# A change to a kernel

A Trainium2 kernel in Tile for eight cores. Each change is traced through the code before it is run; then its result is given, and at the end why.

## The inputs

From the reference program:

~~~python
D_MODEL = 1024
BATCH = 1
SEQ = 128
DEPTH = 4
DEC_BATCH = 1
DEC_SEQ = 512
PAST_LEN = 128
GRID_W = 64
N_MIXERS = 4
N_ATTN = (DEPTH + 3) // 4
N_SGU = (DEPTH + 2) // 4
N_SCONV = (DEPTH + 1) // 4
N_FOURIER = DEPTH // 4
N_HEADS = 16
N_KV_HEADS = 4
HEAD_DIM = 64
Q_PER_KV = N_HEADS // N_KV_HEADS
WINDOW = 128
BLOCK = 128
ROPE_THETA = 10000.0
SGU_CHUNK = 128
SGU_GROUPS = 8
SGU_GROUP_DIM = D_MODEL // SGU_GROUPS
FOURIER_GROUPS = 8
FOURIER_GROUP_DIM = D_MODEL // FOURIER_GROUPS
CONV_W = 3
D_FF = 2816
EPS = 1e-6
NEG_BIG = -1e30
kernel_name = 'hybrid_diffusion_prefix_step'
_drawn_inputs = setup_float32
def setup_float32(seed: int = 0) -> dict:
    key = jax.random.key(0)
    ks = jax.random.split(key, 32)
    D = D_MODEL
    qkv_out = (N_HEADS + 2 * N_KV_HEADS) * HEAD_DIM
    def nrm(k, shape, scale):
        return jax.random.normal(k, shape, jnp.float32) * scale
    return {
        'x_prompt': nrm(ks[0], (BATCH, SEQ, D), 1.0),
        'x_sample': nrm(ks[1], (DEC_BATCH, DEC_SEQ, D), 1.0),
        'cache_k': nrm(ks[2], (DEC_BATCH, N_ATTN, PAST_LEN, N_KV_HEADS, HEAD_DIM), 1.0),
        'cache_v': nrm(ks[3], (DEC_BATCH, N_ATTN, PAST_LEN, N_KV_HEADS, HEAD_DIM), 1.0),
        'c': nrm(ks[4], (DEC_BATCH, D), 1.0),
        'c_ctx': nrm(ks[5], (D,), 1.0),
        'ada_w': nrm(ks[6], (DEPTH, D, 6 * D), 0.5 * D ** -0.5),
        'ada_b': nrm(ks[7], (DEPTH, 6 * D), 0.02),
        'norm_mix_g': 1.0 + nrm(ks[8], (DEPTH, D), 0.02),
        'norm_ffn_g': 1.0 + nrm(ks[9], (DEPTH, D), 0.02),
        'final_g': 1.0 + nrm(ks[10], (D,), 0.02),
        'attn_wqkv': nrm(ks[11], (N_ATTN, D, qkv_out), D ** -0.5),
        'attn_wo': nrm(ks[12], (N_ATTN, N_HEADS * HEAD_DIM, D), (N_HEADS * HEAD_DIM) ** -0.5),
        'attn_sink': nrm(ks[13], (N_ATTN, N_HEADS), 0.5),
        'sgu_w_in': nrm(ks[14], (N_SGU, D, 2 * D), D ** -0.5),
        'sgu_ln_g': 1.0 + nrm(ks[15], (N_SGU, D), 0.02),
        'sgu_w_s': nrm(ks[16], (N_SGU, SGU_GROUPS, SGU_CHUNK, SGU_CHUNK), SGU_CHUNK ** -0.5),
        'sgu_b_s': 1.0 + nrm(ks[17], (N_SGU, SGU_GROUPS, SGU_CHUNK), 0.02),
        'sgu_w_out': nrm(ks[18], (N_SGU, D, D), D ** -0.5),
        'sc_w_in': nrm(ks[19], (N_SCONV, D, 3 * D), D ** -0.5),
        'sc_conv': nrm(ks[20], (N_SCONV, CONV_W, D), CONV_W ** -0.5),
        'sc_w_out': nrm(ks[21], (N_SCONV, D, D), D ** -0.5),
        'fn_w_out': nrm(ks[22], (N_FOURIER, D, D), D ** -0.5),
        'ffn_w_up': nrm(ks[23], (DEPTH, D, 2 * D_FF), D ** -0.5),
        'ffn_conv': nrm(ks[24], (DEPTH, CONV_W, 2 * D_FF), CONV_W ** -0.5),
        'ffn_w_down': nrm(ks[25], (DEPTH, D_FF, D), D_FF ** -0.5),
    }
def setup_float32(seed=0):
    import zlib
    import numpy as np
    out = dict(_drawn_inputs(seed))
    spreads = {}
    factors = {'cache_k': 3.572,
     'cache_v': 2.884,
     'norm_mix_g': 2.983,
     'norm_ffn_g': 4.581,
     'final_g': 8.268,
     'attn_sink': 64.0,
     'sgu_ln_g': 23.505,
     'sgu_b_s': 23.622}
    for name, (base, spread) in spreads.items():
        noise = np.random.default_rng([zlib.crc32(name.encode()), seed]).standard_normal(out[name].shape)
        drawn = base * np.exp(spread * noise) if base else spread * noise
        out[name] = __import__('jax').numpy.asarray(drawn.astype(out[name].dtype))
    for name, factor in factors.items():
        out[name] = (out[name] * factor).astype(out[name].dtype)
    return out
def setup_inputs():
    return {k: jnp.asarray(v).astype(jnp.bfloat16) for k, v in setup_float32(0).items()}
~~~

## The kernel

This version passes the check below. Parts that the changes do not touch are left out, as marked.

~~~python
import numpy as np
import ml_dtypes
import concourse.bass as bass
from concourse import mybir
AL = mybir.AluOpType
AF = mybir.ActivationFunctionType
BF = mybir.dt.bfloat16
F32 = mybir.dt.float32
AX = mybir.AxisListType
MESH = ("core_a", "core_b", "hbm")
GROUPS = [list(range(8))]
W = 644
EPS = 1e-6
def input_shard_spec():
    return {
        "x_prompt": (None, None, MESH),
        "x_sample": (None, None, MESH),
        "cache_k": (None, None, None, ("core_a", "core_b"), None),
        "cache_v": (None, None, None, ("core_a", "core_b"), None),
        "norm_mix_g": (None, MESH),
        "norm_ffn_g": (None, MESH),
        "final_g": (MESH,),
# ... lines 23 to 68 left out
def _col(j):
    return 1 if j == 0 else 131 + 128 * (j - 1)
def _cols(c, cut):
    return ((0, 130), (130, cut), (cut, W))[c]
def _toks(c, cut):
    return ((1, 129), (131, cut), (cut, 643))[c]
def _starts(lo, hi):
    n = -(-(hi - lo) // 128)
    return [lo + 128 * q for q in range(n - 1)] + [hi - 128]
PAD = (129, 130, 643)
TILES = ((0,), (1, 2), (3, 4))
class _Tile:
    def __init__(self, name, shape, dt, cls=None):
        self.name, self.shape, self.dt, self.cls = name, list(shape), dt, cls
        self.real, self.acc, self.uses, self.slot = None, [], 0, None
        self.ids = np.arange(int(np.prod(shape[1:]))).reshape(shape[1:])
        self.esz = 2 if dt == BF else 4
    def __getitem__(self, i):
        return _View(self, (0, self.shape[0]), self.ids, ())[i]
class _View:
    def __init__(self, tile, pr, ids, chain):
        self.tile, self.pr, self.ids, self.chain = tile, pr, ids, chain
    @property
    def shape(self):
        return [self.pr[1] - self.pr[0], *self.ids.shape]
    def __getitem__(self, i):
        if not isinstance(i, tuple):
            i = (i,)
        a, b, _ = i[0].indices(self.pr[1] - self.pr[0])
        return _View(self.tile, (self.pr[0] + a, self.pr[0] + b), self.ids[i[1:]], (*self.chain, ("i", i)))
    def rearrange(self, pat, **kw):
        ids = self.ids.reshape(-1)
        names = pat.split("->")[1].split()[1:]
        if all(n in kw for n in names):
            ids = self.ids.reshape([kw[n] for n in names])
        return _View(self.tile, self.pr, ids, (*self.chain, ("r", pat, kw)))
    def to_broadcast(self, shape):
        return _View(self.tile, self.pr, np.broadcast_to(self.ids, shape[1:]), (*self.chain, ("b", shape)))
# ... lines 107 to 124 left out
def _real(v):
    return v.real() if isinstance(v, _View) else v
class _Op:
    __slots__ = ("eng", "cost", "calls", "deps", "temps", "succ", "prio", "start", "end", "dma", "table", "n", "ins",
                 "paced", "left", "chunk", "cols", "alts", "stage")
class _Engine:
    def __init__(self, rec, eng, real):
        self._rec, self._eng, self._real = rec, eng, real
    def __getattr__(self, name):
        rec, eng, real = self._rec, self._eng, self._real
        def call(*args, **kw):
            outs = [args[0]] if args and "out" not in kw else [kw["out"]]
            if "accum_out" in kw:
                outs.append(kw["accum_out"])
            views = [v for v in (*args, *kw.values()) if isinstance(v, _View)]
            reads = [v for v in views if not any(v is o for o in outs)]
            if name == "matmul" and not kw["start"]:
                reads.append(outs[0])
            rec.add(eng, _cost(eng, name, outs, reads, kw), getattr(real, name), args, kw, outs, reads,
                    table=_TABLE.get(str(kw.get("func")).split(".")[-1]) if eng == "ACT" else None)
        return call
_TABLE = {"Silu": 1, "Gelu_apprx_tanh": 2, "Exp": 3}
def _n(v):
    return v.ids.size
def _cost(eng, name, outs, reads, kw):
    n = max([_n(outs[0])] + [_n(r) for r in reads])
    if eng == "PE":
        return max(25.0, _n(outs[0]) / 1.9)
    if eng == "DVE":
        vs = [v for v in (*outs, *reads) if _n(v) > 2]
        fast = all(v.tile.esz == 2 and v.tile.cls not in ("PS", "PU") for v in vs)
        if name == "scalar_tensor_tensor" or "reduce" in name:
            return 122 + n / 0.96
        if name == "tensor_tensor":
            return 65 + n / (1.92 if fast else 0.96)
        ptr = any(isinstance(kw.get(k), _View) for k in ("scalar1", "scalar2"))
        return (130 if ptr else 65) + n / (3.84 if fast else 0.96)
    if eng == "ACT":
        return 95 + n / 1.4 + 93 * sum(isinstance(kw.get(k), _View) for k in ("bias", "scale")) + (90 if "accum_out" in kw else 0)
    if kw.get("op") == AL.pow:
        return 500 + 80 * n
    return 110 + n * (2.0 if name == "tensor_tensor" else 1.0)
class _Rec:
    LAT = 125.0
    def __init__(self, nc, pool):
        self.nc, self.ops, self.group, self.pool_ = nc, [], None, pool
        self.chunk, self.stage, self.stages = 0, 0, 0
        self.pe = _Engine(self, "PE", nc.tensor)
        self.dve = _Engine(self, "DVE", nc.vector)
        self.act = _Engine(self, "ACT", nc.scalar)
        self.pool = _Engine(self, "POOL", nc.gpsimd)
    def tile(self, name, shape, dt):
        t = _Tile(name, shape, dt)
        t.real = self.pool_.tile(list(shape), dt, name=name)
        return t
    def of_chunk(self, pos):
        def wrap(f):
            def g(*a, **kw):
                was = self.chunk, self.stage
                self.stages += 1
                self.chunk, self.stage = a[pos], self.stages
                f(*a, **kw)
                self.chunk, self.stage = was
            return g
        return wrap
    def temp(self, cls, shape, dt):
        return _Tile(cls, shape, dt, cls)
    def add(self, eng, cost, fn, args, kw, outs, reads, table=None, dma=None, paced=False):
        if self.group is not None and eng == "PE":
            op = self.group
            if op.eng is None:
                op.eng, op.n = "PE", len(self.ops)
                self.ops.append(op)
            op.cost += cost
        else:
            op = self._new(eng, cost)
            op.n = len(self.ops)
            self.ops.append(op)
        op.dma, op.table, op.paced = dma, table, paced
        if eng == "PE":
            op.cols += max(60.0, _n(outs[0])) * (4 if outs[0].tile.cls and reads[0].tile.esz == 4 else 1)
        op.calls.append((fn, args, kw))
        for v, w in [(r, False) for r in reads] + [(o, True) for o in outs]:
            t = v.tile
            mask = np.zeros(t.ids.size, bool)
            mask[v.ids.reshape(-1)] = True
            p0, p1 = v.pr
            keep = []
            for a in t.acc:
                o2, w2, q0, q1, m2 = a
                if (w or w2) and o2 is not op and p0 < q1 and q0 < p1 and (mask & m2).any():
                    op.deps.add(o2)
                    if w and p0 <= q0 and p1 >= q1 and not (m2 & ~mask).any():
                        continue
                if o2 is op and w2 == w and (p0, p1) == (q0, q1):
                    mask |= m2
                    continue
                keep.append(a)
            keep.append((op, w, p0, p1, mask))
            t.acc = keep
            if t.cls and t not in op.temps:
                op.temps.append(t)
                t.uses += 1
        return op
    def either(self, *ways):
        ops, self.ops = self.ops, []
        alts, first = {}, None
        for eng, name, args, kw in ways:
            side = {"DVE": self.dve, "ACT": self.act, "POOL": self.pool}[eng]
            outs = [args[0]] if args and "out" not in kw else [kw["out"]]
            reads = [v for v in (*args, *kw.values()) if isinstance(v, _View) and v is not outs[0]]
            alts[eng] = (_cost(eng, name, outs, reads, kw), [(getattr(side._real, name), args, kw)])
            first = first or (eng, name, args, kw, outs, reads)
        self.ops = ops
        eng, name, args, kw, outs, reads = first
        op = self.add(eng, alts[eng][0], alts[eng][1][0][0], args, kw, outs, reads)
        op.alts = alts
        return op
    def _new(self, eng, cost):
        op = _Op()
        op.eng, op.cost, op.calls, op.deps, op.temps, op.succ = eng, cost, [], set(), [], []
        op.chunk, op.cols, op.alts, op.stage = self.chunk, 0.0, None, self.stage
        op.chunk, op.cols, op.alts, op.stage = self.chunk, 0.0, None, self.stage
        op.dma, op.table, op.ins, op.paced = None, None, None, False
        return op
    def __enter__(self):
        self.group = self._new(None, 0.0)
    def __exit__(self, *a):
        self.group = None
    def draw(self, slots, seed=None, jitter=0.0, lead=(0.0, 0.0, 0.0), recorded=0.0, slack=100.0, backlog=1.0, offs=None):
        ops = self.ops
        rng = np.random.default_rng(seed) if jitter else None
        for o in ops:
            o.succ, o.left = [], len(o.deps)
            o.start = None
        for o in ops:
            for d in o.deps:
                d.succ.append(o)
        for o in reversed(ops):
            span = o.cost + (o.dma[0] + o.dma[1] if o.dma else 0) + self.LAT
            if rng is not None:
                span *= 1 + jitter * rng.standard_normal()
            o.prio = span + max([s.prio for s in o.succ], default=0.0)
        for o in ops:
            o.prio += lead[o.chunk] - recorded * o.n + (offs[o.stage] if offs else 0.0)
        free = {c: [[0.0, i] for i in range(k)] for c, k in slots.items()}
        held, left = {}, {}
        clock = dict.fromkeys(("PE", "DVE", "ACT", "POOL", "SP"), 0.0)
        table, dma = None, 0.0
        TICK, HOT, COLD = 3413.0, 0.513, 0.834
        count = {}
        def pe_run(t, cols, n):
            while cols > 0:
                k = int(t // TICK)
                ns = HOT if count.get(k - 1, 0.0) >= 3100 else COLD
                room = max(1.0, ((k + 1) * TICK - t) / ns)
                c = min(cols, room)
                count[k] = count.get(k, 0.0) + c
                t += c * ns
                cols -= c
            return t
        ready = {e: [] for e in clock}
        for o in ops:
            if not o.left:
                for e in (o.alts or (o.eng,)):
                    ready[e].append((0.0, o))
        order = []
        while len(order) < len(ops):
            best = None
            for e, cand in ready.items():
                if not cand:
                    continue
                t0 = clock[e]
                ests = []
                for i, (r, o) in enumerate(cand):
                    s = max(r, t0)
                    if o.alts:
                        fin = {e2: max(r, clock[e2]) + w[0] + backlog * sum(q.cost for r2, q in ready[e2] if q is not o and r2 <= s and q.prio > o.prio and (not q.alts or q.eng == e2))
                               for e2, w in o.alts.items()}
                        if min(fin.values()) + slack < fin[e]:
                            continue
                    if o.paced:
                        s = max(s, dma - o.dma[0])
                    ok = True
                    for t in o.temps:
                        if id(t) not in held:
                            f = free[t.cls]
                            if not f:
                                ok = False
                                break
                            s = max(s, min(f)[0])
                    if ok:
                        ests.append((s, i, o))
                if not ests:
                    continue
                lo = min(ests, key=lambda q: q[0])[0]
                win = 40.0 if e != "SP" else 0.0
                s, i, o = max((q for q in ests if q[0] <= lo + win), key=lambda q: q[2].prio - (1283 if q[2].table and q[2].table != table else 0))
                if best is None or s < best[0]:
                    best = (s, i, o, e)
            if best is None:
                raise RuntimeError("no place for any temporary: " + str({c: len(f) for c, f in free.items()}))
            s, i, o, e = best
            if o.alts:
                for e2 in o.alts:
                    ready[e2] = [q for q in ready[e2] if q[1] is not o]
                o.eng = e
                o.cost, o.calls = o.alts[e]
            else:
                ready[e].pop(i)
            cost = o.cost
            if o.eng == "PE":
                cost = pe_run(s, o.cols, len(o.calls)) - s
            if o.table and o.table != table:
                cost += 1283
                table = o.table
            o.start, o.end = s, s + cost
            clock[o.eng] = o.end
            done = o.end
            if o.dma:
                lead, dur, tail = o.dma[0], o.dma[1], o.dma[2]
                begin = max(dma, s + lead)
                dma = begin + dur
                done = o.end = begin + dur + tail
            for t in o.temps:
                if id(t) not in held:
                    f = free[t.cls]
                    b = min(f)
                    f.remove(b)
                    held[id(t)], left[id(t)] = b[1], t.uses
                    t.slot = b[1]
                left[id(t)] -= 1
                if not left[id(t)]:
                    free[t.cls].append([done + self.LAT, t.slot])
            for q in o.succ:
                q.left -= 1
                if not q.left:
                    r = max(d.end for d in q.deps) + self.LAT
                    for e2 in (q.alts or (q.eng,)):
                        ready[e2].append((r, q))
            order.append(o)
        self.total = max(o.end for o in ops)
        return order
    def snapshot(self, order):
        return [(o, o.start, o.end, [t.slot for t in o.temps]) for o in order]
    def emit(self, snap, places, tc, dep):
        import bisect
        for o, s, e, sl in snap:
            for t, k in zip(o.temps, sl):
                t.slot = k
                t.real = places[t.cls][k]
            o.start, o.end = s, e
        done = sorted(((o.end, o.n, o) for o, *_ in snap if o.eng != "SP"), key=lambda q: q[:2])
        ends = [q[0] for q in done]
        last = None
        for o, *_ in sorted(snap, key=lambda q: q[1]):
            for fn, args, kw in o.calls:
                o.ins = fn(*[_real(a) for a in args], **{k: _real(v) for k, v in kw.items()})
            if o.paced and o.start > 3000:
                k = bisect.bisect_right(ends, o.start) - 1
                while k >= 0 and (done[k][2].ins is None or done[k][2].eng == "POOL"):
                    k -= 1
                if k >= 0 and done[k][2] is not last:
                    tc.add_manual_dep(o.ins.ins, done[k][2].ins.ins.name, dep, reason="prefetch pace")
def kernel(tc, ins, outs):
    nc = tc.nc
    P = 128
    ins = {k: v[tuple(slice(None) for _ in v.shape)] for k, v in ins.items()}
    outs = [v[tuple(slice(None) for _ in v.shape)] for v in outs]
    small_np, big_np, mine_np = _consts()
    mine_d = nc.inline_tensor(mine_np, name="c_mine")
    small_d = nc.inline_tensor(small_np, name="c_small")
    big_d = nc.inline_tensor(big_np, name="c_big")
    R = _Rec(nc, None)
    T, V, A, G = R.pe, R.dve, R.act, R.pool
    from contextlib import ExitStack
    with ExitStack() as ctx:
        wp = ctx.enter_context(tc.sbuf_pool(name="wp", bufs=1))
        pm = ctx.enter_context(tc.psum_pool(name="pm", bufs=1))
        R.pool_ = wp
        DEP = mybir.DependencyInfo(mybir.DependencyClass.Sync, mybir.DependencyReason.DATA)
        pid = nc.sync.partition_id()
        c128 = pid * 128
        def wt(shape, name, dt=BF):
            return R.tile(name, shape, dt)
        def load(dst, src, eng="SP", rate=None, lead=1300):
            run = dst.shape[-1] * dst.tile.esz
            if rate is None:
                rate = 332.0 if run >= 512 else 0.7 * run
            nbytes = (dst.shape[0] * _n(dst)) * dst.tile.esz
            R.add(eng, 60, nc.sync.dma_start if eng == "SP" else nc.scalar.dma_start, (), dict(out=dst, in_=src),
                  [dst], [], dma=(lead, max(60.0, nbytes / rate), 1500), paced=True)
        xrow = wt([P, 5, P], "xrow")
        load(xrow[:, 0], ins["x_prompt"][0])
# ... lines 419 to 445 left out
        def store(dst, src):
            R.add("SP", 60, nc.sync.dma_start, (), dict(out=dst, in_=src), [], [src], dma=(1300, src.shape[0] * _n(src) * 2 / (332.0 if src.shape[-1] >= 256 or len(src.shape) == 2 else 90.0), 500))
        def wdyn(dst, src, off, n):
            for k in (0, 4):
                load(dst[:, k:k + 4], src.rearrange("(k p) f -> p k f", p=P)[:, k:k + 4, bass.ds(off, n)])
        def wsq(dst, src):
            for k in (0, 4):
                load(dst[:, k:k + 4], src.rearrange("(k p) f -> p k f", p=P)[:, k:k + 4])
# ... lines 454 to 456 left out
        def load_ada(l, ii):
            for i in ii:
                wdyn(ada[l][:, :, i, :], ins["ada_w"][l], c128 + 1024 * i, 128)
        def load_ada_own(l):
            for k in range(8):
                load(ada[l][:, k].rearrange("p i f -> p (i f)"),
                     ins["ada_w"][l].rearrange("(k p) f -> p k f", p=P)[:, k, bass.ds(pid * 768, 768)])
        mine = wt([P, 96], "mine")
        load(mine[:], mine_d[bass.ds(pid * 96, 96)].partition_broadcast(P))
        def load_ffn(l):
            for k2 in range(0, 8, 2):
                for gu in range(2):
                    load(wup[l][:, k2:k2 + 2, gu, :],
                         ins["ffn_w_up"][l].rearrange("(k p) f -> p k f", p=P)[:, k2:k2 + 2, bass.ds(pid * 352 + 2816 * gu, 352)])
            for j in range(3):
                n = 128 if j < 2 else 96
                load(wdn[l][0:n, j, :], ins["ffn_w_down"][l][128 * j:128 * j + n])
# ... lines 474 to 519 left out
                wdyn(wsu[:], ins["sgu_w_in"][0], c128, 128)
                load(wsr[:], ins["sgu_w_s"][0, 0])
                load(bsb[:], ins["sgu_b_s"][0, 0].partition_broadcast(P))
            elif l == 2:
                for i in (2, 1, 0):
                    wdyn(wsc[:, :, i, :], ins["sc_w_in"][0], c128 + 1024 * i, 128)
            if l == 1:
                wsq(wso[:], ins["sgu_w_out"][0])
            elif l == 2:
                wsq(wsco[:], ins["sc_w_out"][0])
            else:
                wsq(wfn[:], ins["fn_w_out"][0])
            load_ffn(l)
        x = wt([P, W], "x", F32)
        hown = wt([P, W], "hown", BF)
        mid = wt([P, W], "mid", BF)
        rb = [wt([P, W], "rb%d" % i, BF) for i in range(2)]
        def pads(t, v):
            for sl in (t[:, 0:130:129], t[:, 130:644:513]):
                G.memset(sl, v)
        pads(hown, 0.0)
        pads(mid, 0.0)
        for r in rb:
            pads(r, -1.0)
        WIDTHS = (130, 258, 260)
        CH = "PAB"
        hh_ = [wt([P, 8, n], "h" + c, BF) for c, n in zip(CH, WIDTHS)]
        mm_ = [wt([P, 8, n], "m" + c, BF) for c, n in zip(CH, WIDTHS)]
        ds_ = [wt([P, 8, n], "ds" + c, BF) for c, n in zip(CH, WIDTHS)]
        dr_ = [wt([P, 8, n], "dr" + c, BF) for c, n in zip(CH, WIDTHS)]
        sa_ = [wt([P, 8, 4], "sa" + c, F32) for c in CH]
        so_ = [wt([P, 4], "so" + c, F32) for c in CH]
        rs_ = [wt([P, 4], "rs" + c, F32) for c in CH]
        sgo = [wt([P, 6], "sgo" + c, F32) for c in CH]
        sga = [wt([P, 8, 6], "sga" + c, F32) for c in CH]
        kvo = wt([P, P], "kvo", BF)
        kva = wt([P, 8, P], "kva", BF)
        kT = wt([P, W], "kT", BF)
        yo = kT[:, 0:640].rearrange("p (j f) -> p j f", j=5, f=P)
        ya = wt([P, 5, 8, P], "ya", BF)
        zt = [wt([P, W], "z%d" % t, BF) for t in range(6)]
        hid = wt([P, 3, W], "hid", BF)
        bi = wt([P, 6, 3], "bi", F32)
        ones_f = wt([P, P], "ones_f", F32)
        G.memset(ones_f[:], 1.0)
        mhalf = wt([P, 5], "mhalf", F32)
        G.memset(mhalf[:], -0.5)
        amo = wt([P, 6, 2], "amo", F32)
        ama = wt([P, 8, 12], "ama", F32)
        shared = [*hh_, *mm_, *dr_, *sa_, *sga, kva, ya, ama]
        cc = ctx.enter_context(tc.collective(replica_groups=GROUPS, shared_outs=[t.real[:] for t in shared], sems=90))
        sem_i = [0]
        def exch(dst, src, **kw):
            s = cc.sems[sem_i[0]]
            sem_i[0] += 1
            def go(d, m):
                inc = cc.remote_dma_broadcast_einops(d, m, remote_sem=s, **kw)
                cc.wait_inc(s, inc, acquire=[d])
            nbytes = _n(dst) * dst.tile.esz
            R.add("POOL", 60, go, (dst, src), {}, [dst], [src], dma=(500, max(34.0, nbytes / 2.81), 450))
        def gather(dst, src):
            exch(dst, src, repeat="R p f -> S p R f")
        def ps(dt=F32):
            return R.temp("PS", [P, 512], F32)
        def copy(out, in_, *more):
            R.either(("ACT", "copy", (out, in_), {}), ("DVE", "tensor_copy", (out, in_), {}), *[(e, "tensor_copy", (out, in_), {}) for e in more])
        def scaled(out, in_, g):
            R.either(("DVE", "tensor_scalar", (), dict(out=out, in0=in_, scalar1=g, scalar2=None, op0=AL.mult)),
                     ("ACT", "activation", (), dict(out=out, in_=in_, func=AF.Copy, scale=g)))
        def shifted(out, in_, g):
            R.either(("ACT", "activation", (), dict(out=out, in_=in_, func=AF.Identity, bias=g)),
                     ("DVE", "tensor_scalar", (), dict(out=out, in0=in_, scalar1=g, scalar2=None, op0=AL.add)))
        def sbtt(out, a, b, op):
            kw = dict(out=out, in0=a, in1=b, op=op)
            R.either(("DVE", "tensor_tensor", (), kw), ("POOL", "tensor_tensor", (), kw))
        def tT(n=520):
            return R.temp("T", [P, n], BF)
        def tF():
            return R.temp("F", [P, 512], F32)
        def tS(n=8):
            return R.temp("S", [P, n], F32)
        def tD():
            return R.temp("D", [P, P], BF)
        def tr(out, a, idn):
            T.matmul(out, a, idn, start=True, stop=True)
        ptr = ps()
        tr(ptr[:, 0:16], crow[:], ident[0:16, 0:16])
        csf = wt([P, 16], "csf", F32)
        A.activation(out=csf[:], in_=ptr[:, 0:16], func=AF.Silu)
        csil = wt([P, 4, 8], "csil")
        V.tensor_copy(csil[:, 0:2].rearrange("p c k -> p (c k)"), csf[:])
        V.tensor_tensor(out=csil[:, 2:4].rearrange("p c k -> p (c k)"), in0=csf[:], in1=csil[:, 0:2].rearrange("p c k -> p (c k)"), op=AL.subtract)
        for j in range(5):
            pt = ps()
            tr(pt[:, 0:128], xrow[:, j], ident)
            copy(x[:, _col(j):_col(j) + 128], pt[:, 0:128])
        pv = ps()
        tr(pv[:, 0:32], rows[:], ident[0:32, 0:32])
        vec = wt([P, 40], "vec", F32)
        V.tensor_copy(vec[:, 0:32], pv[:, 0:32])
        g32 = wt([P, 9], "g32", F32)
        V.tensor_scalar_mul(g32[:, 0:8], vec[:, 24:32], 32.0)
        pv2 = ps()
        tr(pv2[:, 0:32], rows2[:], ident[0:32, 0:32])
        V.tensor_copy(vec[:, 32:37], pv2[:, 0:5])
        V.tensor_scalar_mul(g32[:, 8:9], vec[:, 32:33], 32.0)
        nsink = wt([P, 2], "nsink", F32)
        V.tensor_scalar_mul(nsink[:], sinkb_bf[:], -8.0)
        sink8 = wt([P, 2], "sink8")
        V.tensor_scalar_mul(sink8[:], sinkb_bf[:], 8.0)
        oz = wt([P, 192], "oz")
        G.memset(oz[:, 0:64], 0.0)
        G.memset(oz[:, 128:192], 0.0)
        G.memset(oz[:, 64:128], 1.0)
        mods = wt([P, 4, 6, 2], "mods", F32)
        A1 = wt([P, 4, 2, 2], "A1", F32)
        cvw = wt([P, 6, 4, 3], "cvw", F32)
        nsw = wt([P, 6, 4], "nsw", F32)
        def conv_weights():
            pt = ps()
            tr(pt[:, 0:72], rowc[:], ident[0:72, 0:72])
            V.tensor_copy(cvw[:].rearrange("p a b c -> p (a b c)"), pt[:, 0:72])
            V.tensor_reduce(out=nsw[:].rearrange("p a b -> p (a b)"), in_=cvw[:].rearrange("p a b c -> p (a b) c"),
                                    axis=AX.X, op=AL.add, negate=True)
        def do_ada(l, ii):
            pa = R.temp("PS", [P, 6, 4], F32)
            for i in ii:
                with R:
                    for k in range(8):
                        T.matmul(pa[:, i, :], ada[l][:, k, i, :], csil[:, :, k], start=(k == 0), stop=(k == 7))
            lo, hi = min(ii), max(ii) + 1
            for cd in range(2):
                V.tensor_tensor(out=mods[:, l, lo:hi, cd], in0=pa[:, lo:hi, cd], in1=vec[:, 6 * l + lo:6 * l + hi], op=AL.add)
            V.tensor_tensor(out=mods[:, l, lo:hi, :], in0=mods[:, l, lo:hi, :], in1=pa[:, lo:hi, 2:4], op=AL.add)
            for i in ii:
                if i in (1, 4):
                    n = i // 3
                    V.tensor_scalar(out=A1[:, l, n, :], in0=mods[:, l, i, :], scalar1=1.0,
                                            scalar2=g32[:, 4 * n + l:4 * n + l + 1], op0=AL.add, op1=AL.mult)
        def do_ada_own(l):
            pa = R.temp("PS", [P, 6, 4], F32)
            for i in range(6):
                with R:
                    for k in range(8):
                        T.matmul(pa[:, i, :], ada[l][:, k, i, :], csil[:, :, k], start=(k == 0), stop=(k == 7))
            V.tensor_copy(amo[:], pa[:, :, 0:2])
            V.tensor_tensor(out=amo[:], in0=amo[:], in1=pa[:, :, 2:4], op=AL.add)
            gather(ama[:], amo[:].rearrange("p a b -> p (a b)"))
            pick = R.temp("E", [P, P], F32)
            V.tensor_tensor(out=pick[:, 0:96], in0=ama[:].rearrange("p a b -> p (a b)"), in1=mine[:], op=AL.mult)
            V.reduce_sum(mods[:, l], pick[:, 0:96].rearrange("p (t b c) -> p t c b", t=6, b=8, c=2), axis=AX.X)
            for cd in range(2):
                V.tensor_tensor(out=mods[:, l, :, cd], in0=mods[:, l, :, cd], in1=vec[:, 6 * l:6 * l + 6], op=AL.add)
            for n in range(2):
                V.tensor_scalar(out=A1[:, l, n, :], in0=mods[:, l, 1 + 3 * n, :], scalar1=1.0,
                                scalar2=g32[:, 4 * n + l:4 * n + l + 1], op0=AL.add, op1=AL.mult)
        def rms(c, nt):
            gather(sa_[c][:, :, 0:nt], so_[c][:, 0:nt])
            tot = tS(4)
            V.reduce_sum(tot[:, 0:nt], sa_[c][:, :, 0:nt].rearrange("p r t -> p t r"), axis=AX.X)
            G.tensor_tensor(out=rs_[c][:, 0:nt], in0=tot[:, 0:nt], in1=mhalf[:, 0:nt], op=AL.pow)
            return rs_[c]
        def stats(c, lo, hi):
            st = _starts(lo, hi)
            sq = tT(520)
            A.activation(out=sq[:, 0:hi - lo], in_=x[:, lo:hi], func=AF.Square)
            p1 = ps()
            with R:
                for q, s in enumerate(st):
                    T.matmul(p1[:, q:q + 1], sq[:, s - lo:s - lo + 128], ones[:, 0:1], start=True, stop=True)
            V.tensor_scalar_add(so_[c][:, 0:len(st)], p1[:, 0:len(st)], 128.0 * EPS)
            return st, rms(c, len(st))
        def spread(st, rs, fine=False):
            pb = ps()
            mats = []
            for q, s in enumerate(st):
                dg = R.temp("E", [P, P], F32) if fine else tD()
                scaled(dg[:], ident, rs[:, q:q + 1])
                mats.append((pb[:, s - st[0]:s - st[0] + 128], dg))
            with R:
                for o, dg in mats:
                    T.matmul(o, ones_f[:] if fine else ones, dg[:], start=True, stop=True)
            return pb
        @R.of_chunk(2)
        def norm_full(l, n, c, cut, send):
            (a, b), (lo, hi), cd = _cols(c, cut), _toks(c, cut), min(c, 1)
            if l == 0:
                st = _starts(lo, hi)
                for q, j in enumerate(TILES[c]):
                    sq = tD()
                    A.activation(out=sq[:], in_=xrow[:, j], func=AF.Square, accum_out=so_[c][:, q:q + 1])
                V.tensor_scalar_add(so_[c][:, 0:len(st)], so_[c][:, 0:len(st)], 128.0 * EPS)
                rs = rms(c, len(st))
            else:
                st, rs = stats(c, lo, hi)
            pb = spread(st, rs, fine=(l == 0))
# ... lines 716 to 719 left out
            if send:
                gather(hh_[c][:, :, 0:b - a], hown[:, a:b])
        @R.of_chunk(2)
        def norm_scaled(l, n, c, cut):
            (a, b), (lo, hi), cd = _cols(c, cut), _toks(c, cut), min(c, 1)
            pad = hown[:, 0:130:129] if c == 0 else hown[:, PAD[c]:PAD[c] + 1]
            G.tensor_copy(pad, mods[:, l, 3 * n, cd:cd + 1].to_broadcast([P, pad.shape[1]]))
            scaled(hown[:, lo:hi], x[:, lo:hi], A1[:, l, n, cd:cd + 1])
            gather(hh_[c][:, :, 0:b - a], hown[:, a:b])
            st, rs = stats(c, lo, hi)
            pb = spread(st, rs)
            copy(rb[(2 * l + n) % 2][:, lo:hi], pb[:, 0:hi - lo])
        def proj(lhs, h, n, lo=0, cls="PS"):
            t = R.temp(cls, [P, 512], F32)
            with R:
                for k in range(8):
                    m = lhs(k)
                    T.matmul(t[0:m.shape[-1], 0:n], m, h[:, k, lo:lo + n], start=(k == 0), stop=(k == 7))
            return t
        def add_x(t, off, lo, hi, g):
            V.scalar_tensor_tensor(out=x[:, lo:hi], in0=t[:, off:off + hi - lo], scalar=g, in1=x[:, lo:hi], op0=AL.mult, op1=AL.add)
        def conv(out, z, wv, lo, hi, bias=None, act0=False, pw=128):
            n = hi - lo
            t1 = tT(400)
            if bias is None:
                scaled(t1[0:pw, 0:n], z[0:pw, lo:hi], wv[1])
            else:
                R.either(("ACT", "activation", (), dict(out=t1[0:pw, 0:n], in_=z[0:pw, lo:hi], func=AF.Identity, scale=wv[1], bias=bias)),
                         ("DVE", "tensor_scalar", (), dict(out=t1[0:pw, 0:n], in0=z[0:pw, lo:hi], scalar1=wv[1], scalar2=bias, op0=AL.mult, op1=AL.add)))
            t2 = tT(400)
            if act0:
                t0 = tT(400)
                scaled(t0[0:pw, 0:n], z[0:pw, lo - 1:hi - 1], wv[0])
                sbtt(t2[0:pw, 0:n], t0[0:pw, 0:n], t1[0:pw, 0:n], AL.add)
            else:
                V.scalar_tensor_tensor(out=t2[0:pw, 0:n], in0=z[0:pw, lo - 1:hi - 1], scalar=wv[0], in1=t1[0:pw, 0:n], op0=AL.mult, op1=AL.add)
            V.scalar_tensor_tensor(out=out, in0=z[0:pw, lo + 1:hi + 1], scalar=wv[2], in1=t2[0:pw, 0:n], op0=AL.mult, op1=AL.add)
        def ffn_up(l, c, cut):
# ... lines 758 to 761 left out
            for step in range(6):
# ... lines 763 to 766 left out
                wd_ = 128 if j < 2 else 96
                u = proj(lambda k: wup[l][:, k, gu, 128 * j:128 * j + wd_], hh_[c], b - a, cls="PU")
                z = zt[t][0:wd_]
                V.tensor_tensor(out=z[:, a:b], in0=u[0:wd_, 0:b - a], in1=r[0:wd_, a:b], op=AL.mult)
# ... lines 771 to 780 left out
        def ffn_down(l, c, ca, cb):
            n = cb - ca
            for m in range(8):
                t = ps()
                with R:
                    for j in range(3):
                        kk = 128 if j < 2 else 96
                        T.matmul(t[:, 0:n], wdn[l][0:kk, j, m * 128:(m + 1) * 128], hid[0:kk, j, ca:cb],
                                 start=(j == 0), stop=(j == 2))
                copy(ds_[c][:, m, 0:n], t[:, 0:n])
            exch(dr_[c][:, :, 0:n], ds_[c][:, :, 0:n], rearrange="R p S f -> S p R f")
        def ffn_sum(l, c, ca, cb):
            n = cb - ca
            t = ps()
            with R:
                for r in range(8):
                    T.matmul(t[:, 0:n], ident, dr_[c][:, r, 0:n], start=(r == 0), stop=(r == 7))
            add_x(t, 0, ca, cb, mods[:, l, 5, min(c, 1):min(c, 1) + 1])
        do_ada(0, (1, 0))
        for c in (1, 2, 0):
# ... lines 801 to 810 left out
        def qkv(c):
            h, (a, b), (lo, hi) = hh_[c], _cols(c, 387), _toks(c, 387)
            m = hi - lo
            for dst, wm in ((kT, lambda k: wk[:, k].rearrange("p a b -> p (a b)")), (qT, lambda k: wq[:, k, :])):
                R.stages += 1
                R.stage = R.stages
                u = proj(wm, h, m, lo - a)
                if c == 0:
                    copy(dst[:, 1:129], u[:, 0:m])
                    continue
                raw = tT(400)
                copy(raw[:, 0:m], u[:, 0:m])
# ... lines 823 to 841 left out
        def attend(j):
# ... lines 843 to 849 left out
            for hh in range(2):
# ... lines 851 to 863 left out
                V.reduce_max(mx[:, 0:1], s[:, 0:nk], axis=AX.X)
                V.tensor_scalar(out=mx[:, 1:2], in0=mx[:, 0:1], scalar1=-1.0, scalar2=nsink[:, hh:hh + 1], op0=AL.mult, op1=AL.min)
                dg = tD()
                scaled(dg[:], ident, mx[:, 1:2])
                sT = ps()
                blocks = [kT[r0:r0 + 64, _col(t):_col(t) + 128] for t in kb] + ([ckT[r0:r0 + 64, :]] if j else [])
                with R:
                    for q, kk in enumerate(blocks):
                        T.matmul(sT[:, 128 * q:128 * q + 128], kk, qq, start=(q == 0), stop=False)
                    for q, t in enumerate(kb):
                        if t != j and j:
                            T.matmul(sT[:, 128 * q:128 * q + 128], ident, mnext if t < j else mprev, start=False, stop=False)
                    for q in range(len(blocks)):
# ... lines 877 to 885 left out
                with R:
                    for q, t in enumerate(vt):
                        T.matmul(po[:, 0:128], vz[:, t, vo:vo + 128], pts[:, 128 * q:128 * q + 128], start=(hh == 0 and q == 0), stop=False)
                    for q, t in enumerate(vt):
                        T.matmul(po[:, 128:256], oz[:, vo:vo + 128], pts[:, 128 * q:128 * q + 128], start=False, stop=False)
# ... lines 891 to 895 left out
        def send_mid(c, cut):
            a, b = _cols(c, cut)
            gather(mm_[c][:, :, 0:b - a], mid[:, a:b])
        wsT = wt([P, P], "wsT")
        bim = wt([P, 3, 3], "bim", F32)
# ... lines 901 to 903 left out
        def sgu_init():
            ptr = ps()
            tr(ptr[:, 0:128], wsr[:], ident)
            V.tensor_copy(wsT[:], ptr[:, 0:128])
        @R.of_chunk(0)
        def sgu_in(c):
            (a, b), (lo, hi) = _cols(c, 387), _toks(c, 387)
            h, r, cd, pc = hh_[c], rb[0], min(c, 1), PAD[c]
            if c < 2:
                pv_ = ps()
# ... lines 914 to 928 left out
            n2 = 2 * len(TILES[c])
            gather(sga[c][:, :, 0:n2], sgo[c][:, 0:n2])
            u = proj(lambda k: wsu[:, k, :], h, b - a, cls="PU")
            tu = tT(400)
            V.tensor_tensor(out=tu[:, 0:b - a], in0=u[:, 0:b - a], in1=r[:, a:b], op=AL.mult)
# ... lines 934 to 936 left out
        def sgu_mix(c):
            nt = len(TILES[c])
            st = tS(6)
            V.reduce_sum(st[:, 0:2 * nt], sga[c][:, :, 0:2 * nt].rearrange("p r t -> p t r"), axis=AX.X)
            V.tensor_scalar_mul(st[:, 0:2 * nt], st[:, 0:2 * nt], 1.0 / 1024)
            va = tS(8)
            V.tensor_tensor(out=va[:, 0:nt], in0=st[:, 0:2 * nt:2], in1=st[:, 0:2 * nt:2], op=AL.mult)
            V.tensor_tensor(out=va[:, 0:nt], in0=st[:, 1:2 * nt:2], in1=va[:, 0:nt], op=AL.subtract)
            V.tensor_scalar(out=va[:, 0:nt], in0=va[:, 0:nt], scalar1=0.0, scalar2=EPS, op0=AL.max, op1=AL.add)
            G.tensor_tensor(out=va[:, 4:4 + nt], in0=va[:, 0:nt], in1=mhalf[:, 0:nt], op=AL.pow)
            for q, j in enumerate(TILES[c]):
# ... lines 948 to 959 left out
        def sconv(c):
            (a, b), (lo, hi), pc = _cols(c, 386), _toks(c, 386), PAD[c]
            ca, cb = (1, 129) if c == 0 else (131, 385) if c == 1 else (385, 643)
            h, n, r = hh_[c], b - a, rb[0]
            t = {}
            for i in (2, 1, 0):
                u = proj(lambda k: wsc[:, k, i, :], h, n, cls="PU")
                if i == 0:
                    o = bg[:, a:b]
# ... lines 969 to 983 left out
        def fourier_ch(tiles):
            for j in tiles:
                t = ps()
                T.matmul(t[:, 0:256], hown[:, _col(j):_col(j) + 128], csc, start=True, stop=True)
                copy(gf[:, j], t[:, 0:256])
        def fourier_prompt():
            t = ps()
            T.matmul(t[:, 0:128], gf[:, 0, 0:128], cpm, start=True, stop=False)
            T.matmul(t[:, 0:128], gf[:, 0, 128:256], spm, start=False, stop=True)
            copy(mid[:, 1:129], t[:, 0:128])
        def fourier_tok(lo, hi):
            t = ps()
            with R:
                for j in range(4):
                    for s in range(2):
                        T.matmul(t[:, 0:hi - lo], gf[:, 1 + j, 128 * s:128 * s + 128], dft[:, j, s, lo:hi],
                                 start=(j == 0 and s == 0), stop=(j == 3 and s == 1))
            copy(mid[:, 131 + lo:131 + hi], t[:, 0:hi - lo])
        @R.of_chunk(0)
        def final(c):
            lo, hi = _toks(c, 387)
            yt = tT(520)
            scaled(yt[:, 0:hi - lo], x[:, lo:hi], g32[:, 8:9])
            st, rs = stats(c, lo, hi)
            for q, j in enumerate(TILES[c]):
                pt = ps()
                tr(pt[:, 0:128], yt[:, 128 * q:128 * q + 128], ident)
                scaled(yo[:, j, :], pt[:, 0:128], rs[:, q:q + 1])
                gather(ya[:, j], yo[:, j])
                dst = outs[0][0] if j == 0 else outs[1][0][128 * (j - 1):128 * j]
                store(dst, ya[:, j].rearrange("p r f -> p (r f)"))
        wout = [wo, wso, wsco, wfn]
        cut = [388, 387, 385, 388]
        @R.of_chunk(1)
        def mix_out(l, c):
            (a, b), (lo, hi), cd = _cols(c, cut[l]), _toks(c, cut[l]), min(c, 1)
            t = proj(lambda k: wout[l][:, k, :], mm_[c], b - a)
            add_x(t, lo - a, lo, hi, mods[:, l, 2, cd:cd + 1])
            norm_scaled(l, 1, c, cut[l])
        @R.of_chunk(1)
        def up(l, c):
            ffn_up(l, c, cut[l])
        @R.of_chunk(1)
        def down(l, c):
            ffn_down(l, c, *_toks(c, cut[l] - 1))
        @R.of_chunk(1)
        def total(l, c):
            ffn_sum(l, c, *_toks(c, cut[l] - 1))
            if l < 2:
                norm_scaled(l + 1, 0, c, cut[l] - 1)
            elif l == 2:
                norm_full(3, 0, c, cut[l] - 1, False)
            else:
                final(c)
# ... lines 1038 to 1042 left out
        R.chunk = 0
# ... lines 1044 to 1048 left out
        send_mid(0, 388)
        gather(kva[:], kvo[:])
        for t in range(2):
            store(outs[2 + t][0, 0], kva[:, 0:8:2, 64 * t:64 * t + 64])
        mix_out(0, 1)
        mix_out(0, 2)
# ... lines 1055 to 1085 left out
        down(1, 0)
        mix_out(2, 1)
        total(1, 2)
        up(2, 1)
        total(1, 0)
        prefetch(3)
        sconv(2)
        down(2, 1)
        sconv(0)
        for j in range(4):
            load(dft[:, j], big_d[:, :].rearrange("p (j s f) -> p j s f", j=4, s=2)[:, j])
        mix_out(2, 2)
        do_ada_own(3)
        mix_out(2, 0)
        up(2, 2)
        total(2, 1)
        R.chunk = 1
        fourier_ch((1,))
        down(2, 2)
        up(2, 0)
        down(2, 0)
        total(2, 2)
        R.chunk = 2
        fourier_ch((2, 3, 4))
        total(2, 0)
        R.chunk = 0
        fourier_ch((0,))
        fourier_prompt()
        send_mid(0, 388)
        R.chunk = 1
        fourier_tok(0, 257)
        send_mid(1, 388)
        R.chunk = 2
        fourier_tok(257, 512)
        send_mid(2, 388)
        mix_out(3, 0)
        up(3, 0)
        mix_out(3, 1)
        mix_out(3, 2)
        up(3, 1)
        down(3, 0)
        down(3, 1)
        up(3, 2)
        total(3, 0)
        total(3, 1)
        down(3, 2)
        total(3, 2)
        slots = {"PS": 4, "PU": 4, "T": 18, "F": 3, "F2": 2, "E": 4, "D": 8, "S": 24}
        order = R.draw(slots, seed=2, jitter=0.05, recorded=20.0, lead=(0.0, 0.0, 0.0))
        snap = R.snapshot(order)
        geo = {"T": ([P, 520], BF), "F": ([P, 512], F32), "F2": ([P, 512], F32), "E": ([P, P], F32), "D": ([P, P], BF), "S": ([P, 8], F32)}
        places = {c: [wp.tile(sh, dt, name="%s%d" % (c, i)) for i in range(slots[c])] for c, (sh, dt) in geo.items()}
        for c in ("PS", "PU"):
            places[c] = [pm.tile([P, 512], F32, name="%s%d" % (c, i)) for i in range(slots[c])]
        ctx.enter_context(tc.manual_schedule())
        R.emit(snap, places, tc, DEP)
~~~

## The check

Each version is built for the chip and then run in the instruction-level simulator with its race detector on. The run must end, and the outputs must be finite and agree with the reference within bounds. A version can fail by a data race, a semaphore race, a deadlock, NaN or inf, wrong values, a read of memory that it has not written, or a refusal by the build. The simulator fills memory that was never written with NaN and refuses most reads of bytes that still belong to an earlier tile. Tile gives a tile its slot at its first write; tiles of one tag take their slots in the order in which the code first writes them, while other ready work may be reordered; a deadlock over slots is found when the kernel is built. The race detector takes semaphore waits and drains, with what follows from them, as order. Queue order serves between TensorE's matmuls and transposes, except in the row-tile case below; on another engine it does not order a compute instruction's write after an earlier compute instruction's read, whatever the distance. It also counts as data races, when nothing orders them, two engines on one PSUM bank and 32-partition quadrant, reads included; two matmuls from different row tiles of one tiling mode into one bank and quadrant; and two Pool instructions in which different Q7 cores both read or both write the same 16 partitions, the cores being counted from each operand's start partition. A wait on an engine's compute instruction covers its earlier compute instructions. Most reads of SBUF or PSUM bytes last written under another tensor's name are refused, padding included.

## Change 1, to the kernel above

~~~diff
--- before.py
+++ after.py
@@ -256,9 +256,12 @@
         rng = np.random.default_rng(seed) if jitter else None
         for o in ops:
             o.succ, o.left = [], len(o.deps)
+            if o.alts:
+                o.eng = next(iter(o.alts))
+                o.cost, o.calls = o.alts[o.eng]
             o.start = None
         for o in ops:
-            for d in o.deps:
+            for d in sorted(o.deps, key=lambda d: d.n):
                 d.succ.append(o)
         for o in reversed(ops):
             span = o.cost + (o.dma[0] + o.dma[1] if o.dma else 0) + self.LAT
@@ -288,13 +291,23 @@
             if not o.left:
                 for e in (o.alts or (o.eng,)):
                     ready[e].append((0.0, o))
-        order = []
+        order, pick = [], None
         while len(order) < len(ops):
             best = None
-            for e, cand in ready.items():
-                if not cand:
+            for e in sorted(ready, key=clock.get):
+                cand = ready[e]
+                t0 = clock[e]
+                if not cand or (best is not None and t0 >= best[0]):
                     continue
-                t0 = clock[e]
+                if e == "SP":
+                    if pick is None:
+                        lo = max(t0, dma - 1300, min(q[0] for q in cand))
+                        pick = max((q for q in cand if q[0] <= lo), key=lambda q: q[1].prio)
+                    r, o = pick
+                    s = max(r, t0, dma - o.dma[0]) if o.paced else max(r, t0)
+                    if best is None or s < best[0]:
+                        best = (s, cand.index(pick), o, e)
+                    continue
                 ests = []
                 for i, (r, o) in enumerate(cand):
                     s = max(r, t0)
@@ -325,6 +338,8 @@
             if best is None:
                 raise RuntimeError("no place for any temporary: " + str({c: len(f) for c, f in free.items()}))
             s, i, o, e = best
+            if e == "SP":
+                pick = None
             if o.alts:
                 for e2 in o.alts:
                     ready[e2] = [q for q in ready[e2] if q[1] is not o]
@@ -344,6 +359,7 @@
             if o.dma:
                 lead, dur, tail = o.dma[0], o.dma[1], o.dma[2]
                 begin = max(dma, s + lead)
+                pick = None
                 dma = begin + dur
                 done = o.end = begin + dur + tail
             for t in o.temps:
@@ -362,6 +378,8 @@
                     r = max(d.end for d in q.deps) + self.LAT
                     for e2 in (q.alts or (q.eng,)):
                         ready[e2].append((r, q))
+                        if e2 == "SP":
+                            pick = None
             order.append(o)
         self.total = max(o.end for o in ops)
         return order
@@ -565,8 +583,8 @@
         mhalf = wt([P, 5], "mhalf", F32)
         G.memset(mhalf[:], -0.5)
         amo = wt([P, 6, 2], "amo", F32)
-        ama = wt([P, 8, 12], "ama", F32)
-        shared = [*hh_, *mm_, *dr_, *sa_, *sga, kva, ya, ama]
+        ama_ = [wt([P, 8, 12], "ama%d" % l, F32) for l in range(3)]
+        shared = [*hh_, *mm_, *dr_, *sa_, *sga, kva, ya, *ama_]
         cc = ctx.enter_context(tc.collective(replica_groups=GROUPS, shared_outs=[t.real[:] for t in shared], sems=90))
         sem_i = [0]
         def exch(dst, src, **kw):
@@ -664,6 +682,7 @@
                         T.matmul(pa[:, i, :], ada[l][:, k, i, :], csil[:, :, k], start=(k == 0), stop=(k == 7))
             V.tensor_copy(amo[:], pa[:, :, 0:2])
             V.tensor_tensor(out=amo[:], in0=amo[:], in1=pa[:, :, 2:4], op=AL.add)
+            ama = ama_[l - 1]
             gather(ama[:], amo[:].rearrange("p a b -> p (a b)"))
             pick = R.temp("E", [P, P], F32)
             V.tensor_tensor(out=pick[:, 0:96], in0=ama[:].rearrange("p a b -> p (a b)"), in1=mine[:], op=AL.mult)
@@ -1131,7 +1150,19 @@
         down(3, 2)
         total(3, 2)
         slots = {"PS": 4, "PU": 4, "T": 18, "F": 3, "F2": 2, "E": 4, "D": 8, "S": 24}
-        order = R.draw(slots, seed=2, jitter=0.05, recorded=20.0, lead=(0.0, 0.0, 0.0))
+        HINTS = [-3011, -346, 17273, -2267, -3072, -2444, 0, 0, 15331, 663, 0, -236, -7496, -6354, 15537,
+                3519, 0, -1678, 1384, 0, 485, 0, -13333, -5506, 0, -4490, 0, -14244, -2143, -29829, -9647,
+                -8741, 12062, -2340, 12476, -897, -649, -1522, 0, 0, 0, 1033, -7235, 1115, -170, 0, 0, -345,
+                0, 0, 5405, 44421, -13818, 0, 4558, 0, 2149, 288, 0, -17387, 11242, 1039, 0, 10257, -4412,
+                5587, 22506, -4222, 28202, 20189, -633, 0, 0, 6214, 2813, -2102, 0, 0, 0, 0, -274, -18326,
+                2200, 5404, -5875, -4596, 18728, 0, -2366, 827, 0, -1032, 0, -10867, 4722, 0, 4067, 12187, 0,
+                0, 0, -642, 16642, 0, -523, -34391, 0, -5037, 3665, 0, 22795, 13961, 3193, -232, 0, 0, 0,
+                10456, 0, 410, 26787, 0, -1669, 0, 0, -22675, 508, 0, 20963, 282, 20017, 0, -1665, 6633, -61,
+                -292, -1312, -38808, -12413, 1846, 5996, 0, 0, 0, 0, 0, 0, -25288, -27454, -3336, 0, 3774,
+                -19843, -7805, -27291, -21334, 13138, -27397, 8797, -4963, 12674, 0, 0, 3108, -1162, -26,
+                -6240, 21724, 7339, 0, 0, 10405, -48, 1329, 23499, -21968, 0, -11095, 0, 0, 0, 0, 0, 0,
+                -20952, -7565, 0, -14339, 0, -13499, 0]
+        order = R.draw(slots, seed=611582, jitter=0.05, recorded=16.0, offs=HINTS)
         snap = R.snapshot(order)
         geo = {"T": ([P, 520], BF), "F": ([P, 512], F32), "F2": ([P, 512], F32), "E": ([P, P], F32), "D": ([P, P], BF), "S": ([P, 8], F32)}
         places = {c: [wp.tile(sh, dt, name="%s%d" % (c, i)) for i in range(slots[c])] for c, (sh, dt) in geo.items()}
~~~

### Trace

**Step 1, the hunks in order.**
- `draw` head: each op with `alts` is reset to its first engine, and predecessors are walked in order of `n`.
- `draw` loop: engines are visited by clock, with an early `continue`. SP gets its own branch with a cached `pick`, which skips the temp test.
- Three places set `pick = None`.
- `ama` [128, 8, 12] F32 becomes `ama_`, three such tiles, all in `shared_outs`.
- `do_ada_own` takes `ama_[l - 1]`.
- `draw` is called with another seed, `recorded=16.0` and `offs=HINTS`, so the whole emission order changes.

**Step 2, reset and sorted deps.** `either` fills `op.alts` with the first way first and then adds the op using that way's engine and cost. `next(iter(o.alts))` returns the same engine, so on the single draw here the reset restores values already in place. `o.deps` was a set of objects, whose walk order could vary between processes. It is now sorted by `n`, and the jitter comes from a seeded generator. The draw is repeatable.

**Step 3, the early `continue`.** Can an engine be skipped that would have won? Every candidate start is `max(r, t0)` or later. With `t0 >= best[0]` it cannot satisfy `s < best[0]`. If all engines yield nothing, the `raise` remains. Nothing is lost except tie-breaking.

**Step 4, the SP branch.** First trip: `pick` is None, `t0 = 0`, `dma = 0`, so `lo = max(0, -1300, min r) = 0`. Every load with ready time 0 qualifies, and the highest priority wins with `s = max(0, 0, -1300) = 0`. The clock becomes 60, `begin = 1300`, and `dma` becomes 1300 plus the transfer time.

On a middle trip, say `dma = 50000`, `lo` is 48700, and a paced load starts at 48700 or later. The filter always holds one entry, because `lo` is at least `min(q[0])`.

Can `pick` go stale? It depends on the SP clock, `dma` and the candidates. Issuing an SP op clears it, any DMA clears it (Pool exchanges included), and each SP successor appended clears it. The SP list is rebuilt only for `alts` engines, and no `either` call names SP, so `cand.index(pick)` finds its tuple.

The branch omits the check for free temporaries. Do SP ops hold any? `load` records `[dst]`, and the printed destinations are `wt` tiles. `store` records `[src]`, and its sources are `kva` and `ya`. `wt` tiles come from `R.tile`, which leaves `cls` None, so `o.temps` stays empty. For the printed calls the omission is harmless; loads in left-out lines are not judged.

**Step 5, does emission still follow dependencies?** `emit` sorts by start. A successor becomes ready at `max(d.end) + LAT`, 125 ns after its last predecessor ends. A reused slot is free at `done + LAT`. So each reader is emitted after its writer, and a new holder of a slot after the last user of the old one. Offsets change only `prio`, never these bounds.

Paced loads attach to a done op with `end <= o.start`, which was therefore emitted earlier, so those edges point backward in one total order. Such an order has no cycle among local waits. Every core emits the same order, so the Pool exchanges match across cores as well.

**Step 6, length of `HINTS`.** `offs[o.stage]` needs an entry for every stage. The rows hold 15, 16, 17, 17, 17, 17, 18, 18, 17, 14, 18 and 7 values, 191 in all, so indices run from 0 to 190. `mix_out`, `up`, `down`, `total` and the two nested norm or final stages give 18 per layer, 72 over four layers. The three opening norms and two per `qkv` call are further stages. `qkv` raises `R.stages` inside its loop, and similar counting in `ffn_up` and `attend` is left out. The printed count stays well below 191; the rest cannot be summed. An overflow would need the left-out lines to add more than about 100.

**Step 7, `ama_`.** Growth is 2 × 384 = 768 bytes per partition, too little to sum. Index: the printed call `do_ada_own(3)` gives `ama_[2]`. Layer 0 uses `do_ada`, so layers 1 to 3 map to 0 to 2. `gather(ama[:], ...)` writes all 8 × 12 values under the new tile's name, `wait_inc` acquires it, and only then does `tensor_tensor(... in0=ama[:] ...)` read it through the recorded dependency. Each tile is in `shared_outs`.

With one buffer, a peer's gather for layer 2 could land before this core had read layer 1; with three, each is filled once per run. `amo` is still reused, but the exchange reads it as `src`, and the next `tensor_copy` into it depends on that op.

**Step 8, cross-core reuse under the new order.** Could a fast core overwrite a peer's buffer before the peer reads it, now that the order has moved? For each shared buffer filled more than once, look for a data chain.
- `hh_[c]`: a new `norm_scaled(l, 1, c)` follows `mm_[c]`, which needs the peer's `mid`, formed from its read of `hh_[c]`. A new `norm_scaled(l + 1, 0, c)` follows `dr_[c]`, which needs the peer's `ds_`, computed after its `ffn_up` projections.
- `dr_[c]`: the peer's `ffn_sum` read feeds x, then its next `hh_` gather, without which no core can form the next `ds_`.
- `mm_[c]`: read in `mix_out`, which feeds x and the following `hh_` gather.
- `sa_[c]`: read into `rs_`, then `rb` or `hown`, which the peer's next contribution uses.
- Layer 3 skips one `hh_` send, but its `mid` comes from x after `total(2, c)`, so the peer's `up(2, c)` reads are over.
- `sga`, `kva` and `ya[:, j]` are filled once.

These are data dependences, so no reordering by priority breaks them.

**Step 9, PSUM.** There are four "PS" and four "PU" tiles of one bank each, eight in all. Could reordered matmuls break accumulation? Each `proj` runs as one `with R` group. `po` in `attend` starts only at `hh == 0 and q == 0`; a matmul with `start` false lists its output as a read, so the second head's group depends on the first. `fourier_prompt`'s second matmul does the same. A bank passes on only after its evacuating reader, so matmuls from different row tiles in successive holders are separated by that reader. The Trainium skill's PSUM page says a `first_mm` clears the bank's bits and not its data, so finished neighbours such as `pa[:, i]` survive.

**Step 10, semaphores.** `sem_i` advances at recording time, which this diff leaves in the same sequence. Each exchange keeps its own entry of `cc.sems`, within the 90 as before, since no exchange is added. No wait can be met by another exchange's increment.

**Step 11, forecast.** No fault follows from the printed lines. The riskiest new access is the gather into `ama_[l - 1]` and its read by `pick`; the `acquire=[d]` wait plus the recorded dependency closes it. Residual doubt lies in the drawn order finding places for every temporary and in the stage count against 191 entries. The version should pass.

Verdict before the run: it passes the check (chance of passing: 84 in 100).

### Result

The version passed the check.

## Why change 1 passed

A near version failed with a data race:

~~~text
concourse.bass_interp.WorkerRaceCondition: Worker process crashed during simulation: 1 (exit code 1), 2 (exit code 1), 3 (exit code 1), 4 (exit code 1), 5 (exit code 1), 6 (exit code 1), 7 (exit code 1)
Worker 1 raised bass_rust.RaceCondition: Multi-core race on ama_175: prior op issued by core 0, current op issued by core 2 (detected on core 0)
WRITE(ama_175) without proper synchronization with prior op READ(ama_175) which is core 0 DVE instruction #165, but this WRITE is only synchronized with core 0 DVE instructions through #164.
[cut]
~~~

From that version to this one (the hunks that bear on the fault; one other is left out):

~~~diff
--- before.py
+++ after.py
@@ -581,6 +584,6 @@
         G.memset(mhalf[:], -0.5)
         amo = wt([P, 6, 2], "amo", F32)
-        ama = wt([P, 8, 12], "ama", F32)
-        shared = [*hh_, *mm_, *dr_, *sa_, *sga, kva, ya, ama]
+        ama_ = [wt([P, 8, 12], "ama%d" % l, F32) for l in range(3)]
+        shared = [*hh_, *mm_, *dr_, *sa_, *sga, kva, ya, *ama_]
         cc = ctx.enter_context(tc.collective(replica_groups=GROUPS, shared_outs=[t.real[:] for t in shared], sems=90))
         sem_i = [0]
@@ -680,4 +683,5 @@
             V.tensor_copy(amo[:], pa[:, :, 0:2])
             V.tensor_tensor(out=amo[:], in0=amo[:], in1=pa[:, :, 2:4], op=AL.add)
+            ama = ama_[l - 1]
             gather(ama[:], amo[:].rearrange("p a b -> p (a b)"))
             pick = R.temp("E", [P, P], F32)
@@ -1147,12 +1151,17 @@
         total(3, 2)
         slots = {"PS": 4, "PU": 4, "T": 18, "F": 3, "F2": 2, "E": 4, "D": 8, "S": 24}
-        HINTS = [0, -34249, 0, 0, 0, 0, 0, 0, 0, 0, 0, 0, 0, 0, 0, 0, 0, 0, 0, 0, 0, 0, 0, 0, 0, 0, 0, 0, 0,
-                0, 0, 0, 0, 6143, 0, 0, 0, 0, 0, 0, 0, 0, 0, 0, 0, 0, 0, 0, 0, 0, 0, 0, 0, 0, 0, 0, 0, 0, 0,
-                0, 7945, 0, 0, 0, 0, 0, 0, -6217, 0, 0, 0, 0, 0, 0, 0, 0, 0, 0, 0, 0, 0, 0, 0, 0, 0, 0, 2005,
-                0, 0, 0, 0, 0, 0, 0, 0, 0, 0, 0, 0, -1795, 0, 0, 0, 0, 0, 0, 0, 0, 0, 0, 0, 0, 0, 2263, 0, 0,
-                0, 0, -765, 0, 0, 0, 0, 0, 0, 0, 0, 0, 2493, 0, 0, 0, 0, 0, 0, 0, 0, -2020, 0, 0, 0, 0, 0, 0,
-                0, 0, 0, 0, 0, 0, 0, 0, 0, 0, 0, 0, 0, 0, 0, 0, 0, 0, 0, 0, 0, 0, 0, 0, 0, 0, 0, 0, 0, 0, 0,
-                0, 0, 0, 4577, 0, 0, 0, 0, 0, 0, 0, 0, 0, 0, 0, 0]
-        order = R.draw(slots, seed=147134, jitter=0.5, recorded=20.0, offs=HINTS)
+        HINTS = [-3011, -346, 17273, -2267, -3072, -2444, 0, 0, 15331, 663, 0, -236, -7496, -6354, 15537,
+                3519, 0, -1678, 1384, 0, 485, 0, -13333, -5506, 0, -4490, 0, -14244, -2143, -29829, -9647,
+                -8741, 12062, -2340, 12476, -897, -649, -1522, 0, 0, 0, 1033, -7235, 1115, -170, 0, 0, -345,
+                0, 0, 5405, 44421, -13818, 0, 4558, 0, 2149, 288, 0, -17387, 11242, 1039, 0, 10257, -4412,
+                5587, 22506, -4222, 28202, 20189, -633, 0, 0, 6214, 2813, -2102, 0, 0, 0, 0, -274, -18326,
+                2200, 5404, -5875, -4596, 18728, 0, -2366, 827, 0, -1032, 0, -10867, 4722, 0, 4067, 12187, 0,
+                0, 0, -642, 16642, 0, -523, -34391, 0, -5037, 3665, 0, 22795, 13961, 3193, -232, 0, 0, 0,
+                10456, 0, 410, 26787, 0, -1669, 0, 0, -22675, 508, 0, 20963, 282, 20017, 0, -1665, 6633, -61,
+                -292, -1312, -38808, -12413, 1846, 5996, 0, 0, 0, 0, 0, 0, -25288, -27454, -3336, 0, 3774,
+                -19843, -7805, -27291, -21334, 13138, -27397, 8797, -4963, 12674, 0, 0, 3108, -1162, -26,
+                -6240, 21724, 7339, 0, 0, 10405, -48, 1329, 23499, -21968, 0, -11095, 0, 0, 0, 0, 0, 0,
+                -20952, -7565, 0, -14339, 0, -13499, 0]
+        order = R.draw(slots, seed=611582, jitter=0.05, recorded=16.0, offs=HINTS)
         snap = R.snapshot(order)
         geo = {"T": ([P, 520], BF), "F": ([P, 512], F32), "F2": ([P, 512], F32), "E": ([P, P], F32), "D": ([P, P], BF), "S": ([P, 8], F32)}
~~~

The weak place is reuse of a shared buffer across layers. For `hh_`, `mm_`, `dr_` and `sa_` a data chain holds: a peer cannot form its next push until this core's read has fed a value sent to it. `do_ada_own` has no such chain. Its `amo` comes from `ada[l]` and `csil`, so a peer's push for a later layer needs nothing this core computed from the earlier one.

The line that keeps it right is `ama_ = [wt([P, 8, 12], "ama%d" % l, F32) for l in range(3)]`, with `ama = ama_[l - 1]`: no layer writes bytes that another layer reads.

The near version has the single `ama`. Its message gives a WRITE to `ama_175` issued by core 2, unsynchronized with core 0's DVE READ #165 and ordered only after DVE work through #164. The read is likely the `tensor_tensor` with `in0=ama[:]`. The deciding rule is the message's: a remote write must be ordered after the receiver's read. `cc.wait_inc(s, inc, acquire=[d])` only makes this core's later accesses wait for arrival; it holds back no peer.

The passing kernel before the change also had one `ama`. There, likely, the order drawn with `seed=2` put other traffic from core 0 behind the read before the next push; the near version's `HINTS` and seed lost that.

On a chip. No chip run of this version is shown, and a pass in the simulator leaves that open.

The trace in hindsight. The forecast was right, and step 7 decided it. It says that with one buffer "a peer's gather for layer 2 could land before this core had read layer 1", which is the hazard the near version's run reports on `ama_175`. Step 8 supplies the data chains for the other shared buffers.

Recounting gives 191 entries in `HINTS`, 72 stages from the four wrapped functions with their nested norm and final stages, and 2 × 384 = 768 bytes. 

The mapping of layers 1 and 2 in step 7 rests on calls that are left out, as do parts of step 8 (`ffn_up`, `sgu_in`, `sconv`) and the stage total in step 6. The pass settles the two open doubts: every temporary found a place, and the stage count fits `HINTS`.

To carry over. When a change redraws the order of a multi-core kernel, check for each shared buffer filled more than once whether the sender's next push depends on data from the receiver's last read; where it does not, separate buffers, or a sender that waits for a signal sent after the receiver's read, keep it right in any drawn order.
